# A change to a kernel

A Trainium2 kernel in raw Bass. Each change is traced through the code before it is run; then its result is given, and at the end why.

## The inputs

From the reference program:

~~~python
D_MODEL = 1024
BATCH = 1
SEQ = 256
DEPTH = 1
D_PLE = 256
HEAD_DIM = 64
ROPE_DIM = HEAD_DIM // 4
ROPE_THETA = 500000.0
N_HEADS_A = 8
N_HEADS_B = 8
WIDTH_A = N_HEADS_A * HEAD_DIM
WIDTH_B = N_HEADS_B * HEAD_DIM
N_IDX_HEADS = 8
IDX_DIM = 64
TOPK_MAX = 256
Q_BLOCK = 128
EPS = 1e-6
NEG = -1e30
SPLITS = (WIDTH_A, HEAD_DIM, HEAD_DIM, WIDTH_A,
          N_IDX_HEADS * IDX_DIM, IDX_DIM, N_IDX_HEADS,
          WIDTH_B, WIDTH_B, WIDTH_B, N_HEADS_B, WIDTH_B)
D_IN = sum(SPLITS)
DEPTH_2 = 2
N_MIXERS = 2
MEM_LEN = 256
MEM_HEADS = 4
MEM_WIDTH = MEM_HEADS * HEAD_DIM
TOK_WIDTH = D_MODEL - MEM_WIDTH
MOBA_HEADS = TOK_WIDTH // HEAD_DIM
MOBA_BLOCK = 256
MOBA_TOPK = 3
Q_CHUNK = 128
POOL_WINDOWS = (2, 4, 8, 16)
POOL_GROUPS = len(POOL_WINDOWS)
POOL_GROUP_WIDTH = TOK_WIDTH // POOL_GROUPS
D_FF = 4 * D_MODEL
ROPE_THETA_2 = 10000.0
NEG_2 = -1e30
N_POOL_LAYERS = (DEPTH_2 + 1) // 2
N_MOBA_LAYERS = DEPTH_2 // 2
_drawn_inputs = setup_inputs
def setup_inputs(seed=0):
    out = dict(first_inputs(seed))
    for name, value in second_inputs(seed + 1).items():
        if name != "x":
            out[name + "_2"] = value
    return out
def setup_inputs(seed=0):
    import zlib
    import numpy as np
    out = dict(_drawn_inputs(seed))
    spreads = {}
    factors = {'g_post': 4.299,
     'g_ple': 4.56,
     'g_mem_2': 8.0,
     'moba_q_gain_2': 8.0,
     'moba_k_gain_2': 8.0,
     'mem_q_gain_2': 8.0,
     'mem_k_gain_2': 8.0}
    for name, (base, spread) in spreads.items():
        noise = np.random.default_rng([zlib.crc32(name.encode()), seed]).standard_normal(out[name].shape)
        drawn = base * np.exp(spread * noise) if base else spread * noise
        out[name] = __import__('jax').numpy.asarray(drawn.astype(out[name].dtype))
    for name, factor in factors.items():
        out[name] = (out[name] * factor).astype(out[name].dtype)
    return out
~~~

## The kernel

This version passes the check below. Parts that the changes do not touch are left out, as marked.

~~~python
from contextlib import ExitStack
import numpy as np
import concourse.bass as bass
from concourse import mybir
ALU = mybir.AluOpType
ACT = mybir.ActivationFunctionType
AX = mybir.AxisListType
F32 = mybir.dt.float32
F32R = mybir.dt.float32r
BF16 = mybir.dt.bfloat16
P = 128
S = 256
NT = S // P
D = 1024
KT = D // P
# ... lines 16 to 18 left out
IN_BLOCKS = [(1152 + 440 * b, 440) for b in range(6)] + [(384 * b, 384) for b in range(3)]
NBLK_IN = len(IN_BLOCKS)
NBLK_LOOP = 4
CIN = IN_BLOCKS[0][1]
CB = 512
UNIT = 4 * CB
# ... lines 25 to 32 left out
TOKW = 768
# ... lines 34 to 38 left out
RAW_IN = 4
RING = 4
# ... lines 41 to 46 left out
U_GATE = U_PLE + 1
U_KV0 = U_GATE + 4
U_POOL = U_KV0 + 2
U_OUT0 = U_POOL + 4
U_FF0 = U_OUT0 + 4
U_MOBA0 = U_FF0 + 4 * FF
U_MOBA = U_MOBA0 + 2
U_OUT1 = U_MOBA + 8
# ... lines 55 to 61 stand in the diff
N_IDX = 4
N_GATES = 8
RUN1, RUN2, RUN3 = range(0, 12), range(12, 14), range(14, 22)
def kind_of(n):
    return "idx" if n < N_IDX else HEADS[2 * (n - N_IDX)][0]
def width0(n):
    return S if kind_of(n).startswith("mem") else P
def own_k(n):
# ... lines 70 to 111 left out
MOBA_AT = {piece: 256 * n for n, piece in enumerate(q for b in MOBA_BLOCKS for q in b)}
G_H = 0
G_MERGED = G_H + 4
# ... lines 115 to 127 left out
GAIN_PRE, GAIN_MIX, GAIN_MEM, GAIN_MLP, GAIN_HEAD = 0, 8, 24, 40, 56
def build(nc, a, out):
    with ExitStack() as ctx:
        def sb(name, shape, dt=F32):
            return ctx.enter_context(nc.sbuf_tensor(name, shape, dt))
        def sem(name):
            return ctx.enter_context(nc.semaphore(name))
        raw = sb("raw", [P, RAW, UNIT])
        w_hi = sb("w_hi", [P, RING, UNIT], F32R)
# ... lines 137 to 139 left out
        a_hi = sb("a_hi", [P, KT, S], F32R)
        a_lo = sb("a_lo", [P, KT, S], F32R)
# ... lines 142 to 146 left out
        k_own = sb("k_own", [P, 2, S])
        k_shared = sb("k_shared", [P, 2, S])
        memkv = sb("memkv", [P, 2, NT, CB])
        ident = sb("ident", [P, P])
# ... lines 151 to 156 left out
        gain_cols = sb("gain_cols", [P, 60])
# ... lines 158 to 175 left out
        bank = [ctx.enter_context(nc.psum_tensor(f"bank{i}", [P, 512], F32)) for i in range(8)]
        b_t, b_io, b_s0, b_s1, b_v, b_tr = bank[2], bank[3], bank[4], bank[5:7], bank[7], bank[6:8]
        b_hid = bank[4:8]
        def bank_mixed(q, t):
            return (bank[t], bank[4 + 2 * t])[q]
        def group_bank(g):
            if g - G_MLP0 in (2, 3) or g - G_MLP1 in (2, 3):
                return bank[g % 2]
            if G_TOK0 <= g < G_MLP0:
                return bank[5 + (g - G_TOK0) % 2]
            return bank[4 + g] if g < 4 else b_tr[g % 2]
# ... lines 187 to 197 left out
        pre_rows, gain_rows = memkv[0:8, 0, 0, 0:P], memkv[0:52, 0, 0, P:2 * P]
        landing = [raw[:, 0, :], raw[:, 1, :], m[:, 0:UNIT], m[:, UNIT:2 * UNIT]]
# ... lines 200 to 211 left out
        raw_landed = [sem(f"raw_landed{i}") for i in range(RAW_IN)]
        hi_ready, lo_ready, unit_used = sem("hi_ready"), sem("lo_ready"), sem("unit_used")
        free_a, free_v = sem("banks_free_a"), sem("banks_free_v")
        tr_ready, tr_hi, tr_lo = sem("tr_ready"), sem("tr_hi"), sem("tr_lo")
        x_landed, const_landed, mem_landed, p_landed, bc_landed = (sem(n) for n in (
            "x_landed", "const_landed", "mem_landed", "p_landed", "bc_landed"))
        pool_landed, x_again, out_landed = sem("pool_landed"), sem("x_again"), sem("out_landed")
        consts_made, gains_tr, gains_made = sem("consts_made"), sem("gains_tr"), sem("gains_made")
        sq_done, rstd_done = sem("sq_done"), sem("rstd_done")
        qk_tr, qk_cp, gate_tr, gate_th, gate_cp = (sem(n) for n in ("qk_tr", "qk_cp", "gate_tr", "gate_th", "gate_cp"))
        idx_acc, sel_made, zeros_made, v_made = sem("idx_acc"), sem("sel_made"), sem("zeros_made"), sem("v_made")
        rope_idx, rope_dsa = sem("rope_idx"), sem("rope_dsa")
        f_abs, f_ln, f_log, c_ready, c_made = sem("f_abs"), sem("f_ln"), sem("f_log"), sem("c_ready"), sem("c_made")
        s_ready, max_done, exp_done, p_ready, pt_ready, pt_cp_a, pt_cp_v, pv_done = (sem(n) for n in (
            "s_ready", "max_done", "exp_done", "p_ready", "pt_ready", "pt_cp_a", "pt_cp_v", "pv_done"))
# ... lines 227 to 232 stand in the diff
        d_ready, y_ready, y_made = sem("d_ready"), sem("y_ready"), sem("y_made")
        ff_relu, ff_sq, ff_hi, ff_lo, rstd_sq = sem("ff_relu"), sem("ff_sq"), sem("ff_hi"), sem("ff_lo"), sem("rstd_sq")
        head_sum, ident_made = sem("head_sum"), sem("ident_made")
        act_chain, vec_chain, pool_chain = sem("act_chain"), sem("vec_chain"), sem("pool_chain")
        class Linker:
            def __init__(self, eng, chain):
                self.eng, self.chain, self.n = eng, chain, 0
# ... lines 240 to 247 left out
        def pair_cols(pr):
# ... lines 249 to 264 left out
            src = pool[:, :, TOKW:] if lay == 0 else h_moba[:, :, MOBA_AT[9]:MOBA_AT[9] + S]
            return dict(q=src[:, :, c:c + P], k=memkv[:, lay, :, c:c + P], v=memkv[:, lay, :, S + c:S + c + P])
# ... lines 267 to 273 left out
        def k_of(n):
            return k_shared if kind_of(n) in ("idx", "dsa") else k_own
# ... lines 276 to 287 left out
        def unit_source(u):
            def cut(w, half_, c, n=CB):
                return w.rearrange("(k p) n -> p k n", p=P)[:, 4 * half_:4 * half_ + 4, c * n:c * n + n]
            if u < U_MERGE:
                c, n = IN_BLOCKS[u // 2]
                return a["w_in"][0].rearrange("(k p) n -> p k n", p=P)[:, 4 * (u % 2):4 * (u % 2) + 4, c:c + n]
            if U_MERGE <= u < U_BR:
                return cut(a["w_merge"][0], u % 2, (u - U_MERGE) // 2)
            if U_BR <= u < U_WO:
                return cut(a["w_branch_b" if u < U_BR + 2 else "w_branch_a"][0], 0, (u - U_BR) % 2)
            if U_WO <= u < U_KV1:
                return cut(a["w_out"][0], (u - U_WO) % 2, (u - U_WO) // 2)
            if u == U_PLE:
                return a["w_ple"][0].rearrange("(k p) n -> p k n", p=P)
            if U_GATE <= u < U_KV0:
                return cut(a["w_ple_gate"][0], (u - U_GATE) % 2, (u - U_GATE) // 2)
            if U_KV0 <= u < U_POOL:
                return cut(a["w_mem_kv_2"][0], u - U_KV0, 0)
            if U_POOL <= u < U_OUT0:
                return cut(a["w_in_pool_2"][0], (u - U_POOL) % 2, 1 - (u - U_POOL) // 2)
            if U_OUT0 <= u < U_FF0:
                return cut(a["w_out_2"][0], (u - U_OUT0) % 2, (u - U_OUT0) // 2)
            if U_MOBA0 <= u < U_OUT1:
                n = u - U_MOBA0
                i, j = MOBA_BLOCKS[n // 2]
                w = a["w_in_moba_2"][0].rearrange("(k p) (j n) -> p k j n", p=P, n=S)
                return w[:, 4 * (n % 2):4 * (n % 2) + 4, i:j + 1:j - i, :]
            if U_KV1 <= u < U_PLE:
                return cut(a["w_mem_kv_2"][1], u - U_KV1, 0)
            if U_OUT1 <= u < U_FF1:
                kts, c = OUT1_KTILES[(u - U_OUT1) // 2], (u - U_OUT1) % 2
                w = a["w_out_2"][1].rearrange("(k p) n -> p k n", p=P)
                return [w[:, kt:kt + 2, c * CB:c * CB + CB] for kt in kts[::2]]
            base, lay = (U_FF0, 0) if u < U_MOBA0 else (U_FF1, 1)
            r = u - base
            if r < 2:
                return cut(a["w_ff1_2"][lay], r, 0)
            i, r = divmod(r - 2, 4)
            if r < 2 and i < FF - 1:
                return cut(a["w_ff1_2"][lay], r, i + 1)
            return a["w_ff2_2"][lay].rearrange("(i k p) n -> p i k n", p=P, k=4)[:, i, :, (r % 2) * CB:(r % 2) * CB + CB]
# ... lines 329 to 333 left out
        def unit_size(u):
            return 4 * IN_BLOCKS[u // 2][1] if u < U_MERGE else UNIT
# ... lines 336 to 346 left out
        def _(sp):
            def load(u, slot, src, n):
                ahead = RAW_IN if isinstance(u, int) and u < U_MERGE else RAW
                if not isinstance(u, int) or u >= ahead:
                    sp.wait_ge(lo_ready, u - ahead + 1)
                if isinstance(src, list):
                    for j, part in enumerate(src):
                        sp.dma_start(landing[slot][:, j * 2 * CB:(j + 1) * 2 * CB].rearrange("p (k n) -> p k n", k=2), part)\
                            .then_inc(raw_landed[slot], 16)
                elif len(src.shape) == 3:
                    sp.dma_start(landing[slot][:, 0:n].rearrange("p (k n) -> p k n", k=src.shape[1]), src)\
                        .then_inc(raw_landed[slot], 16)
                else:
                    dst = landing[slot][:, 0:n].rearrange("p (k j n) -> p k j n", k=src.shape[1], j=2)
                    for j in range(2):
                        sp.dma_start(dst[:, :, j, :], src[:, :, j, :]).then_inc(raw_landed[slot], 16)
# ... lines 363 to 370 stand in the diff
                load_plain(base, base + 2)
                with sp.Fori(0, FF - 1) as i:
                    for r in range(2):
                        load(base + 2 + 4 * i + r, (base + r) % RAW,
                             w1[:, 4 * r:4 * r + 4, bass.ds(i * CB + CB, CB)], UNIT)
                    for r in range(2):
# ... lines 377 to 383 stand in the diff
            sp.wait_ge(x_half, X_FF1 + 1)
            sp.dma_start(out[0].rearrange("(t p) n -> p t n", p=P)[:, :, 0:CB], x[:, :, 0:CB]).then_inc(out_landed, 16)
            for t in range(NT):
                sp.wait_ge(x_tile, t + 1)
                sp.dma_start(out[0, t * P:(t + 1) * P, CB:D], x[:, t, CB:D]).then_inc(out_landed, 16)
            sp.wait_ge(out_landed, 16 * (1 + NT))
# ... lines 390 to 395 stand in the diff
                     (mask[:], a["c_mask"]), (tri[:], a["c_tri"]),
                     (bias_f[:], a["b_forget"][0].partition_broadcast(P)),
                     (rope_a[:], a["c_rope_a"].rearrange("c (t p) n -> p c t n", p=P)),
                     (rope_m[:], a["c_rope_m"].rearrange("c (t p) n -> p c t n", p=P)),
                     (head_gain[:, 0, :], a["moba_q_gain_2"][0].partition_broadcast(P)),
                     (head_gain[:, 1, :], a["moba_k_gain_2"][0].partition_broadcast(P)),
                     *((gain_rows[48 + 2 * i:50 + 2 * i, h * HD:h * HD + HD], a[name])
# ... lines 403 to 405 left out
            def rstd(r, count, cols, eps):
                link(gp.tensor_scalar(stat[:, 1, r, 0:cols], stat[:, 0, r, 0:cols], 1.0 / count, eps, ALU.mult, ALU.add))
# ... lines 408 to 411 left out
            gp.tensor_scalar(stat[:, 3, 0, 0:NT], stat[:, 2, 0, 0:NT], 0.5, None, ALU.mult).then_inc(half_rstd, 1)
            for dst, src in small:
                gp.dma_start(dst, src).then_inc(const_landed, 16)
            assert len(small) == N_SMALL
# ... lines 416 to 418 left out
            def rotate(c0, done):
                v = pj[:, :, c0:c0 + 9 * HD].rearrange("p t (n d) -> p t n d", d=HD)
                x1, x2 = v[:, :, :, 0:8], v[:, :, :, 8:16]
                for t in range(NT):
                    cs, sn = (rope_a[:, q, t, :].unsqueeze(1).to_broadcast([P, 9, 8]) for q in range(2))
                    for q, (src, f) in enumerate(((x1, cs), (x2, sn), (x2, cs), (x1, sn))):
                        gp.tensor_tensor(rope_t[:, q, t], src[:, t], f, ALU.mult).then_inc(*link.step())
# ... lines 426 to 446 left out
            gp.wait_ge(tr_ready, G_MERGED + 4)
# ... lines 448 to 455 left out
            def head_factor(what):
# ... lines 457 to 459 left out
                link(gp.tensor_scalar(r, hstat[:, i, 0, :], 1.0 / HD, EPS, ALU.mult, ALU.add))
# ... lines 461 to 468 left out
            def memk_norm(what):
                v = normed_heads(what)
                gp.tensor_tensor(v, v, head_factor(what), ALU.mult).then_inc(memk_made, 1)
            def norm_and_rotate(what):
# ... lines 473 to 476 left out
                if w:
                    link(gp.tensor_tensor(scaled, v, head_factor(what), ALU.mult))
                    gp.tensor_tensor(v, scaled, cos, ALU.mult).then_inc(*link.step())
                    link(gp.tensor_tensor(by_sin, scaled, sin, ALU.mult))
                else:
                    link(query_power(what))
                    link(gp.tensor_tensor(by_sin, v, sin, ALU.mult))
                    link(gp.tensor_tensor(v, v, cos, ALU.mult))
# ... lines 485 to 507 left out
            def rstd_squared(r):
                gp.wait_ge(rstd_done, r + 1)
                gp.tensor_tensor(stat[:, 3, r, 0:NT], stat[:, 2, r, 0:NT], stat[:, 2, r, 0:NT], ALU.mult).then_inc(rstd_sq, 1)
# ... lines 511 to 513 left out
            for w in range(2):
                for t in range(NT):
                    for c in range(2):
                        for h in (0, HD // 2):
                            gp.tensor_tensor(rot_tab[:, w, t, c, h:h + HD // 2], rope_m[:, c, t, :],
                                             head_gain[:, w, h:h + HD // 2], ALU.mult).then_inc(*link.step())
# ... lines 520 to 530 left out
        def _(act):
            def split(u, slot, land, n):
                act.wait_ge(raw_landed[land], 16 * landed(u))
                if u >= RING:
                    act.wait_ge(unit_used, u - RING + 2)
                act.activation(w_hi[:, slot, 0:n], landing[land][:, 0:n], ACT.Copy).then_inc(hi_ready, 1)
            def unit(u):
                v = u + LOOK
                if v < N_UNITS:
                    split(v, v % RING, land_slot(v), unit_size(v))
            def group(g, dst, k, gain=None):
                act.wait_ge(tr_ready, g + 1)
                ps = group_bank(g)
                if gain is None:
                    act.activation(dst[:, k:k + 2, :], ps[:, :].rearrange("p (k n) -> p k n", k=2), ACT.Copy)\
                       .then_inc(tr_hi, 1)
                else:
                    act.activation(dst[:, k, :], ps[:, 0:S], ACT.Copy, scale=gain_cols[:, gain + k:gain + k + 1])
                    act.activation(dst[:, k + 1, :], ps[:, S:2 * S], ACT.Copy,
                                   scale=gain_cols[:, gain + k + 1:gain + k + 2]).then_inc(tr_hi, 1)
            def groups(g0, first, dst, gain=None):
                for q in range(first, first + 2):
                    group(g0 + q, dst, 2 * q, gain)
            def squares(r, src, junk):
                for t in range(NT):
                    act.activation(junk[t], src[:, t], ACT.Square, accum_out=stat[:, 0, r, t:t + 1])\
                       .then_inc(sq_done, 1)
            def squares_half(r, c, src):
                for t in range(NT):
                    ins = act.activation(m_hi[:, t, c * CB:c * CB + CB], src[t], ACT.Square,
# ... lines 561 to 568 left out
            def scaled(dst, k, r, n=CB):
                act.wait_ge(rstd_done, r + 1)
                act.activation(dst, bank[pair_bank(k)][:, 0:n], ACT.Copy, scale=stat[:, 2, r, 0:1]).then_inc(free_a, 1)
            def evac(k):
# ... lines 573 to 576 left out
                if kind == "merge":
                    c = (k - B_MERGE) * CB
                    for t in range(NT):
                        ins = act.activation(m_sig[:, t, c:c + CB], bank[pair_bank(k) + t][:, :], ACT.Tanh,
# ... lines 581 to 607 left out
            def copy_qk(n):
                act.wait_ge(qk_tr, n + 1)
                if kind_of(n)[:3] == "mem":
                    g = GAIN_HEAD + int(kind_of(n)[3])
                    ins = act.activation(qT[:], b_io[:, 0:S], ACT.Copy, scale=gain_cols[:, g:g + 1])
                else:
                    ins = act.activation(qT[:], b_io[:, 0:S], ACT.Copy)
                if own_k(n):
                    act.wait_ge(zeros_made, 1)
                    act.activation(k_of(n)[0:HD, 0, :], b_io[0:HD, S:2 * S], ACT.Copy)
                    ins = act.activation(k_of(n)[HD:P, 1, :], b_io[HD:P, S:2 * S], ACT.Copy)
# ... lines 619 to 638 left out
            def out_hi(n):
                pr = n - N_IDX
                if pr < N_GATES:
                    act.wait_ge(pair_tmp, pr + 1)
                    act.activation(b_hi[:, pair_ktile(pr), :], gated[:], ACT.Copy).then_inc(pair_hi, 1)
                    return
                act.wait_ge(pv_done, pr + 1)
                for h in range(2):
                    rows = slice(HD * h, HD * h + HD)
                    ins = act.activation(b_hi[rows, pair_ktile(pr), :], b_v[rows, h * S:h * S + S], ACT.Copy)
# ... lines 649 to 654 left out
            def copy_pt(n):
                act.wait_ge(pt_ready, n - N_IDX + 1)
                act.activation(probT[:, 0:2 * S], b_t[:, :], ACT.Copy).then_inc(pt_cp_a, 1)
            def step(run, n):
# ... lines 659 to 671 left out
                    act.activation(nmx[:, 0, 0, :], fgt[:, 1, 0, 0:2], ACT.Exp)
                if gate_at(n) is not None:
                    gate_tanh(gate_at(n))
                if n - 2 in run and n - 2 >= N_IDX:
                    out_hi(n - 2)
                if n <= run[-1]:
                    fill(n)
# ... lines 679 to 699 stand in the diff
                    c = j + LOOK
                    act.wait_ge(raw_landed[c % RAW_IN], (i + (c // RAW_IN + 1)) * 16)
                    act.wait_ge(unit_used, i * 4 + (c - RING + 2))
                    act.activation(w_hi[:, c % RING, 0:4 * CIN], landing[c % RAW_IN][:, 0:4 * CIN], ACT.Copy)\
                       .then_inc(hi_ready, 1)
                    if j % 2:
                        act.wait_ge(unit_used, i * 4 + (j + 2))
                        act.activation(proj[:, bass.ds((i * 2 + j // 2) * CIN + IN_BLOCKS[0][0], CIN)],
                                       bank[2 * (j // 2)][:, 0:CIN], ACT.Copy, scale=stat[:, 2, 0, 0:1]).then_inc(free_a, 1)
# ... lines 709 to 719 left out
            squares_half(2, 0, [bank[pair_bank(B_WO) + t][:, :] for t in range(NT)])
# ... lines 721 to 727 left out
            squares_half(2, 1, [bank[pair_bank(B_WO + 1) + t][:, :] for t in range(NT)])
            unit(U_KV1)
            group(G_P, a_hi, 6)
# ... lines 731 to 735 left out
            for c in range(2):
                act.wait_ge(ple_block, c + 1)
                for t in range(NT):
                    ins = act.activation(e_tok[:, t, c * CB:c * CB + CB], bank[pair_bank(B_PLE + c) + t][:, :], ACT.Copy)
                ins.then_inc(free_a, 1)
            def gate_half(c):
                for t in range(NT):
                    ins = act.activation(m_hi[:, t, c * CB:c * CB + CB], bank[pair_bank(B_GATE + c) + t][:, :], ACT.Tanh,
# ... lines 744 to 766 left out
            def mlp(base, lay, r, gx, gain):
# ... lines 768 to 773 left out
                def hidden_hi(n, used, k=0):
                    act.wait_ge(ff_sq, n)
                    act.wait_ge(unit_used, used)
                    act.activation(b_hi[:, k:k + 4, :], hidden, ACT.Copy).then_inc(ff_hi, 1)
# ... lines 778 to 782 left out
                def chunk(i, peeled):
                    for r_ in range(4):
# ... lines 785 to 787 left out
                        else:
                            act.wait_ge(raw_landed[(base + c) % RAW], (i * 2 + landed(base + c)) * 16)
                            act.wait_ge(unit_used, i * 4 + (base + c - RING + 2))
                            act.activation(w_hi[:, (base + c) % RING, :], raw[:, (base + c) % RAW, :], ACT.Copy)\
                               .then_inc(hi_ready, 1)
# ... lines 793 to 808 left out
            def copy_d(q):
                act.wait_ge(d_ready, 2 * q + 1)
                act.activation(dT[:, 2 * q:2 * q + 2, 0, :], bank[0][0:GC, :].rearrange("p (g n) -> p g n", g=2), ACT.Copy)\
# ... lines 812 to 826 left out
            group(G_TOK0, b_hi, 0)
            out_hi(second)
            group(G_TOK0 + 1, b_hi, 2)
            unit(U_OUT0)
            group(G_TOK0 + 2, b_hi, 4)
# ... lines 832 to 835 left out
            mlp(U_FF0, 0, 5, G_MLP0, GAIN_MLP)
# ... lines 837 to 856 left out
        def _(dve):
# ... lines 858 to 862 left out
            def split(v):
                n = unit_size(v)
                dve.wait_ge(hi_ready, v + 1)
                dve.tensor_tensor(w_lo[:, v % RING, 0:n], landing[land_slot(v)][:, 0:n],
                                  w_hi[:, v % RING, 0:n].bitcast(F32), ALU.subtract).then_inc(lo_ready, 1)
            def group(g, hi, lo, k, gain=None):
                dve.wait_ge(tr_hi, g + 1)
                ps = group_bank(g)
                if gain is None:
                    dve.tensor_tensor(lo[:, k:k + 2, :], ps[:, :].rearrange("p (k n) -> p k n", k=2),
                                      hi[:, k:k + 2, :].bitcast(F32), ALU.subtract).then_inc(tr_lo, 1)
                else:
                    for q in range(2):
                        ins = dve.scalar_tensor_tensor(lo[:, k + q, :], ps[:, q * S:q * S + S],
                                                       gain_cols[:, gain + k + q:gain + k + q + 1],
                                                       hi[:, k + q, :].bitcast(F32), ALU.mult, ALU.subtract)
                    ins.then_inc(tr_lo, 1)
# ... lines 880 to 936 left out
            def add_half(c, b, r=None):
                for t in range(NT):
                    xs = x[:, t, c * CB:c * CB + CB]
                    if r is None:
                        ins = dve.tensor_tensor(xs, xs, bank[b + t][:, :], ALU.add)
                    else:
                        ins = dve.scalar_tensor_tensor(xs, bank[b + t][:, :], stat[:, 3, r, t:t + 1], xs, ALU.mult, ALU.add)
                ins.then_inc(x_half, 1)
            def select_round(n):
                if n == 0:
                    for c in (0, P + P):
                        ins = dve.scalar_tensor_tensor(score[:, c:c + P], mask[:], FILL, score[:, c:c + P], ALU.mult, ALU.add)
# ... lines 949 to 955 left out
                if n == TOPK // 8 - 1:
                    link(dve.tensor_scalar(sel_b[:], score[:], TAKEN / 2, NEG, ALU.is_ge, ALU.mult))
# ... lines 958 to 960 left out
            def add_scores(n):
                for t in range(NT):
                    dve.wait_ge(exp_done, 2 * n + t + 1)
                for h in range(2):
                    for t, c, w in ((0, 0, P), (1, P, S)):
                        src, w_ = prob_of(n, t)[:, h, :], wis[:, t, 2 * n + h:2 * n + h + 1]
                        if n + h == 0:
                            ins = dve.tensor_scalar(score[:, c:c + w], src, w_, None, ALU.mult)
                        else:
                            ins = dve.scalar_tensor_tensor(score[:, c:c + w], src, w_, score[:, c:c + w], ALU.mult, ALU.add)
# ... lines 971 to 974 left out
            def maxima(n):
                pr = n - N_IDX
                for t in range(NT):
                    dve.wait_ge(s_ready, 2 * n + t + 1)
                    link(dve.tensor_reduce(mx[:, pr, t, :], logits_of(n, t), AX.X, ALU.max))
                    if pr < N_GATES:
                        ins = dve.tensor_scalar(nmx[:, pr, t, :], mx[:, pr, t, :], -SCALE, None, ALU.mult)
                    else:
                        if kind_of(n)[:3] == "mem":
                            dve.wait_ge(memq_made, int(kind_of(n)[3]) + 1)
                        ins = dve.scalar_tensor_tensor(nmx[:, pr, t, :], mx[:, pr, t, :], -1.0, query_factor(n, t),
                                                       ALU.mult, ALU.mult)
                    ins.then_inc(max_done, 1)
            def normalise(n):
                pr = n - N_IDX
                for t in range(NT):
                    dve.wait_ge(exp_done, 2 * n + t + 1)
                    link(dve.reciprocal(prec[:, pr, t], psums[:, pr, t]))
                    for h in range(2):
                        p_h = prob_of(n, t)[:, h, :]
                        ins = dve.tensor_scalar(p_h, p_h, prec[:, pr, t, h:h + 1], None, ALU.mult)
                ins.then_inc(p_ready, 1)
            def gate_product(n):
# ... lines 998 to 1002 left out
                for h in range(2):
                    rows = slice(HD * h, HD * h + HD)
                    ins = dve.scalar_tensor_tensor(gated[rows], b_v[rows, h * S:h * S + S], 0.5, gate_s[rows],
                                                   ALU.mult, ALU.mult)
# ... lines 1007 to 1020 left out
            def gate_sum(g):
# ... lines 1022 to 1024 left out
                dve.scalar_tensor_tensor(gate_s[:], gate_t[:], 1.0, b_t[:, 0:S], ALU.add, ALU.mult).then_inc(gate_cp, 1)
            def copy_pt(n):
                src, dst = second_keys(n)
                dve.wait_ge(pt_ready, n - N_IDX + 1)
                dve.tensor_copy(probT[:, dst], src).then_inc(pt_cp_v, 1)
# ... lines 1030 to 1059 left out
            def forget_input():
# ... lines 1061 to 1064 left out
                link(dve.tensor_scalar(fgt[:, 4], fgt[:, 0], -1.0, None, ALU.mult))
                dve.tensor_tensor(fgt[:, 1], fgt[:, 0], fgt[:, 4], ALU.min).then_inc(f_abs, 1)
                link(dve.tensor_scalar(fgt[:, 5], fgt[:, 0], 0.0, None, ALU.min))
                link(dve.tensor_tensor(pick_b[:], ident[:, 0:8], ident[:, 32:40], ALU.add))
                link(dve.tensor_tensor(pick_b[:], pick_b[:], ident[:, 64:72], ALU.add))
# ... lines 1070 to 1076 left out
            def forget_sums():
                dve.wait_ge(c_ready, 1)
                dve.tensor_copy(gain_cols[:, 8:60], b_t[:, S:S + 52]).then_inc(*link.step())
                link(dve.tensor_scalar(c_rest, b_t[:, 0:S], -1.0 / SCALE, None, ALU.mult))
                dve.tensor_tensor(gain_cols[:, GAIN_HEAD:GAIN_HEAD + 2], gain_cols[:, GAIN_HEAD:GAIN_HEAD + 2],
                                  gain_cols[:, GAIN_HEAD + 2:GAIN_HEAD + 4], ALU.mult).then_inc(*link.step())
                link(dve.tensor_copy(c_b[:], c_rest))
                link(dve.tensor_tensor(c_rest, c_rest, c_b[:], ALU.subtract))
                link(dve.tensor_copy(c_next, c_rest))
                dve.tensor_copy(c_b[32:64], c_next[32:64])
                dve.tensor_tensor(c_b[64:P], c_rest[64:P], c_next[64:P], ALU.subtract).then_inc(c_made, 1)
            for zero in (k_own, k_shared):
                ins = dve.memset(zero[:], 0.0)
            ins.then_inc(zeros_made, 1)
            dve.sem_inc(free_v, 2)
# ... lines 1092 to 1100 stand in the diff
            dve.wait_ge(rstd_done, 1)
            with dve.Fori(0, NBLK_LOOP // 2) as i:
                for j in range(4):
                    c = j + LOOK
                    dve.wait_ge(hi_ready, i * 4 + (c + 1))
                    dve.tensor_tensor(w_lo[:, c % RING, 0:4 * CIN], landing[c % RAW_IN][:, 0:4 * CIN],
                                      w_hi[:, c % RING, 0:4 * CIN].bitcast(F32), ALU.subtract).then_inc(lo_ready, 1)
                    if j % 2:
                        dve.wait_ge(unit_used, i * 4 + (j + 2))
                        dve.tensor_scalar(proj[:, bass.ds((i * 2 + j // 2) * CIN + (DIN + IN_BLOCKS[0][0]), CIN)],
                                          bank[2 * (j // 2) + 1][:, 0:CIN], stat[:, 2, 0, 1:2], None, ALU.mult)\
# ... lines 1112 to 1115 left out
            link(dve.tensor_scalar(wis[:], pj[:, :, WI:WI + 8], IDX_SCALE, None, ALU.mult))
            for n in steps_of(RUN1):
                step(RUN1, n)
            for c in range(2):
                cols = slice(c * CB, c * CB + CB)
                unit_ = U_BR + 2 + c
                if c:
                    unit(U_BR + 3)
                    groups(G_MERGED, 0, a_hi, a_lo)
# ... lines 1125 to 1127 left out
                for t in range(NT):
                    ins = dve.scalar_tensor_tensor(tok[:, t, cols], m_sig[:, t, cols], 1.0,
                                                   bank[pair_bank(B_BR + 2 + c) + t][:, :], ALU.add, ALU.mult)
# ... lines 1131 to 1134 left out
            groups(G_MERGED, 2, a_hi, a_lo)
# ... lines 1136 to 1142 left out
            group(G_P, a_hi, a_lo, 6)
            dve.wait_ge(rstd_done, 3)
            dve.wait_ge(x_again, 16)
            for c in range(2):
                cols = slice(c * CB, c * CB + CB)
                for t in range(NT):
                    ins = dve.scalar_tensor_tensor(m_hi[:, t, cols], bank[pair_bank(B_WO + c) + t][:, :],
                                                   stat[:, 2, 2, t:t + 1], gain_bc[:, cols], ALU.mult, ALU.mult)
# ... lines 1151 to 1153 left out
            def gated_half(c):
                cols = slice(c * CB, c * CB + CB)
                dve.wait_ge(free_a, freed(B_GATE + c, "a"))
                dve.scalar_tensor_tensor(e_tok[:, :, cols], m_hi[:, :, cols], 1.0, e_tok[:, :, cols], ALU.add, ALU.mult)\
# ... lines 1158 to 1161 left out
            groups(G_X, 0, a_hi, a_lo)
# ... lines 1163 to 1165 left out
            groups(G_X, 2, a_hi, a_lo)
# ... lines 1167 to 1175 left out
            for t in range(NT):
                ins = dve.tensor_tensor(tok[:, t, :], e_tok[:, t, :], gain_bc[:], ALU.mult)
            link(ins)
            dve.wait_ge(rstd_done, 4)
            for c in range(2):
                cols = slice(c * CB, c * CB + CB)
                for t in range(NT):
                    ins = dve.scalar_tensor_tensor(x[:, t, cols], tok[:, t, cols], stat[:, 2, 3, t:t + 1], x[:, t, cols],
                                                   ALU.mult, ALU.add)
                ins.then_inc(x_half, 1)
            unit(U_KV0)
            groups(G_MIX0, 0, a_hi, a_lo, GAIN_MIX)
# ... lines 1188 to 1191 left out
            def mlp(base, lay, gx, gain):
                def hidden_square(n):
                    dve.wait_ge(ff_relu, n * 4)
                    dve.tensor_tensor(hidden, hidden, hidden, ALU.mult).then_inc(ff_sq, 1)
# ... lines 1196 to 1199 left out
                groups(gx, 2, a_hi, a_lo, gain)
# ... lines 1201 to 1203 left out
                def chunk(i, peeled):
                    for r in range(4):
# ... lines 1206 to 1208 left out
                        else:
                            dve.wait_ge(hi_ready, i * 4 + (base + c + 1))
                            dve.tensor_tensor(w_lo[:, (base + c) % RING, :], raw[:, (base + c) % RAW, :],
                                              w_hi[:, (base + c) % RING, :].bitcast(F32), ALU.subtract).then_inc(lo_ready, 1)
# ... lines 1213 to 1225 left out
            def out_projection(u, k, gx, gain):
# ... lines 1227 to 1231 left out
                groups(gx, 0, a_hi, a_lo, gain)
# ... lines 1233 to 1235 left out
            groups(G_MIX0, 2, a_hi, a_lo, GAIN_MIX)
# ... lines 1237 to 1241 left out
            def copy_d(q):
                dve.wait_ge(d_ready, 2 * q + 2)
                dve.tensor_copy(dT[:, 2 * q:2 * q + 2, 1, :], bank[1][0:GC, :].rearrange("p (g n) -> p g n", g=2))\
                   .then_inc(d_copied_v, 1)
            def scale_mixed(q):
                cols = slice(q * 2 * GW, q * 2 * GW + 2 * GW)
                dve.wait_ge(y_ready, q + 1)
                for t in range(NT):
                    ins = dve.tensor_tensor(tok[:, t, cols], bank_mixed(q, t)[:, 0:2 * GW], gain_bc[:, cols], ALU.mult)
# ... lines 1251 to 1267 left out
            group(G_TOK0, b_hi, b_lo, 0)
            scale_mixed(1)
            out_lo(second)
            group(G_TOK0 + 1, b_hi, b_lo, 2)
            group(G_TOK0 + 2, b_hi, b_lo, 4)
            out_projection(U_OUT0, B_OUT0, G_MLP0, GAIN_MLP)
            mlp(U_FF0, 0, G_MLP0, GAIN_MLP)
            groups(G_MIX1, 0, a_hi, a_lo, GAIN_MIX + 8)
            block_done(U_MOBA0 - 1)
            add_half(1, 2, 5)
            groups(G_MIX1, 2, a_hi, a_lo, GAIN_MIX + 8)
# ... lines 1279 to 1295 left out
            groups(G_MLP1, 0, a_hi, a_lo, GAIN_MLP + 8)
# ... lines 1297 to 1299 left out
            for t in range(NT):
                dve.wait_ge(tile_done, t + 1)
                xs = x[:, t, CB:D]
                dve.scalar_tensor_tensor(xs, bank[2 + t][:, :], stat[:, 3, 7, t:t + 1], xs, ALU.mult, ALU.add)\
                   .then_inc(x_tile, 1)
        @block.tensor
        def _(pe):
            def product(u, slot, hi, lo, k0, banks, first, last, n=CB, kts=4, col=0, used=True, mid=(), ks=None):
                pe.wait_ge(lo_ready, u + 1)
                pitch = n if kts == 4 else D
                for k in ks or range(kts):
# ... lines 1311 to 1314 left out
                    for t in range(NT):
                        ts = slice(t * P, t * P + P)
                        for q, (xa, wa) in enumerate(((hi, w_hi), (hi, w_lo), (lo, w_hi))):
# ... lines 1318 to 1322 left out
            def product_by_tiles(u, hi, lo, k0, banks):
                pe.wait_ge(lo_ready, u + 1)
                for t in range(NT):
                    ts = slice(t * P, t * P + P)
                    for k in range(4):
                        w = slice(k * CB, k * CB + CB)
                        for q, (xa, wa) in enumerate(((hi, w_hi), (hi, w_lo), (lo, w_hi))):
                            ins = pe.matmul(banks[t][:, :], xa[:, k0 + k, ts], wa[:, u % RING, w],
# ... lines 1331 to 1341 stand in the diff
                            ins = pe.matmul(banks[t][:, 0:n], xa[:, k0 + k, t * P:t * P + P], wa[:, u, k * n:k * n + n],
                                            start=k0 + k + q == 0, stop=k0 + k == D // P - 1 and q == 2)
                ins.then_inc(unit_used, 1)
            def blocks_read(k):
                pe.wait_ge(free_a, freed(k, "a"))
                pe.wait_ge(free_v, freed(k, "v"))
            def banks_free(k):
                before = [j for j in range(k) if pair_bank(j) == pair_bank(k)]
                blocks_read(before[-1] if before else -1)
            def banks_of(k):
                return bank[pair_bank(k):pair_bank(k) + 2]
# ... lines 1353 to 1357 left out
            def group(g, src, k):
                if g >= 4:
                    pe.wait_ge(tr_lo, g - 1)
                ps = group_bank(g)
                for kk in range(2):
                    for t in range(NT):
                        ins = pe.transpose(ps[:, kk * S + t * P:kk * S + t * P + P],
                                           src[:, t, (k + kk) * P:(k + kk) * P + P], ident[:])
                ins.then_inc(tr_ready, 1)
            def groups(g0, src, q, ready, count):
                def work():
                    pe.wait_ge(ready, count)
                    group(g0 + (0 if g0 == G_P else q), src, 2 * q if g0 != G_P else 0)
# ... lines 1371 to 1378 left out
            def lower(g0, src, ready, count):
                return {2: groups(g0, src, 0, ready, count), 3: groups(g0, src, 1, ready, count)}
            def upper(g0, src, ready, count):
                return ({0: split_by(g0, 0), 2: both(split_by(g0, 1), groups(g0, src, 2, ready, count)),
                         3: groups(g0, src, 3, ready, count)},
                        {0: split_by(g0, 2), 2: split_by(g0, 3)})
            def qk_parts(n):
# ... lines 1386 to 1402 left out
                for i, what in enumerate(("q", "k") if own_k(n) else ("q",)):
                    for t in range(NT):
                        ins = pe.transpose(b_io[:, i * S + t * P:i * S + t * P + P], cols[what][:, t], ident[:])
                ins.then_inc(qk_tr, 1)
            def gate_part(g):
# ... lines 1408 to 1411 left out
                src = pair_cols(g)["gate"]
                for t in range(NT):
                    ins = pe.transpose(b_t[:, t * P:t * P + P], src[:, t], ident[:])
# ... lines 1415 to 1446 left out
            def transposes(n):
# ... lines 1448 to 1454 left out
                for h in range(2):
                    for t in range(NT):
                        pe.transpose(b_t[:, h * S + t * P:h * S + t * P + P], prob_of(n, t)[:, h, 0:P], ident[:])
# ... lines 1458 to 1460 left out
                for h in range(2):
                    for i, t in enumerate(range(NT) if w0 == S else (1,)):
                        ins = pe.transpose(second[:, h, i * P:i * P + P], prob_of(n, t)[:, h, P:S], ident[:])
# ... lines 1464 to 1480 left out
            def one_fill(fill_, mid=()):
# ... lines 1482 to 1489 left out
                hi, lo = (b_hi, b_lo) if kind in ("brb", "out") else (a_hi, a_lo)
# ... lines 1491 to 1498 left out
            def step(run, n):
# ... lines 1500 to 1516 left out
                for fill_ in fill_of(n):
                    one_fill(fill_)
                if n == 2:
                    pe.wait_ge(f_log, 1)
                    pe.matmul(b_t[:, 0:S], f_rep[:, 0], tri[:], start=True, stop=False)
                    pe.matmul(b_t[:, P:S], f_rep[:, 1], tri[:, 0:P], start=False, stop=True)
                    pe.transpose(b_t[:, S:S + 52], gain_rows, ident[0:52, 0:52]).then_inc(c_ready, 1)
# ... lines 1524 to 1533 stand in the diff
                for r in range(2):
                    pe.wait_ge(free_a, i * 2 + (r + 1))
                    pe.wait_ge(free_v, i * 2 + (r + 1))
                    for half_ in range(2):
                        j = 2 * r + half_
                        if j < by_terms:
                            product_by_terms(j, a_hi, a_lo, 4 * half_, bank[2 * r:2 * r + 2], CIN)
                        else:
                            product(i * 4 + j, j, a_hi, a_lo, 4 * half_, bank[2 * r:2 * r + 2], half_ == 0, half_ == 1, CIN)
# ... lines 1543 to 1546 left out
            dense(2 * NBLK_LOOP, NBLK_LOOP, a_hi, a_lo, ((), first_parts(RUN1[0], NBLK_LOOP - 1)))
# ... lines 1548 to 1555 left out
            dense(U_WO, B_WO, a_hi, a_lo, upper(G_MERGED, tok, merged, 2))
            dense(U_WO + 2, B_WO + 1, a_hi, a_lo, tuple({1: groups(G_MEM1, tok, 2 * r, mem_landed, 16),
# ... lines 1558 to 1561 left out
            for c in range(2):
                banks_free(B_PLE + c)
                product(U_PLE, U_PLE % RING, a_hi, a_lo, 6, banks_of(B_PLE + c), True, True, CB, 2, c * CB, used=False,
# ... lines 1565 to 1571 left out
            dense(U_GATE, B_GATE, a_hi, a_lo, mids)
            dense(U_GATE + 2, B_GATE + 1, a_hi, a_lo, ((), {0: groups(G_MEM0, tok, 2, mem_landed, 16),
# ... lines 1574 to 1577 left out
            def mlp(base, lay, gx, x_before, after):
                def up(u, half_, slot, mid=(), read=None):
                    pe.wait_ge(lo_ready, u + 1)
                    for k in range(4):
                        if k in mid:
                            mid[k]()
                        for f in range(4):
# ... lines 1585 to 1587 left out
                            for q, (wa, xa) in enumerate(((w_hi, a_hi), (w_hi, a_lo), (w_lo, a_hi))):
# ... lines 1589 to 1595 left out
                def chunk(i, first, last):
# ... lines 1597 to 1601 left out
                    for c in range(2):
                        if last and c and base == U_FF1:
                            product_by_tiles(N_UNITS - 1, b_hi, b_lo, 4, bank[2:4])
                            continue
                        u, slot = (base + 4 * FF - 2 + c, (base + 4 * FF - 2 + c) % RING) if last else (i * 4 + (base + 4 + c), s[2 + c])
                        product(u, slot, b_hi, b_lo, 4 if last else 0, bank[2 * c:2 * c + 2], first, last,
# ... lines 1608 to 1612 left out
            dense(U_POOL, B_POOL, a_hi, a_lo, upper(G_MIX0, x, x_half, X_PLE + 2))
            def pooled(q):
                for c in range(2):
                    if q:
                        pe.wait_ge(d_copied_v if c else d_copied_a, q)
                    for i in range(2):
                        g = 2 * q + i
                        cols = slice(g * GW + c * GC, g * GW + c * GC + GC)
                        out = bank[c][0:GC, i * S:i * S + S]
# ... lines 1622 to 1633 left out
            product(U_POOL + 2, (U_POOL + 2) % RING, a_hi, a_lo, 0, banks_of(B_POOL + 1), True, False,
                    mid={2: lambda: qk_parts(first)})
            product(U_POOL + 3, (U_POOL + 3) % RING, a_hi, a_lo, 4, banks_of(B_POOL + 1), False, True,
# ... lines 1637 to 1657 left out
            mlp(U_FF0, 0, G_MLP0, X_OUT0, lower(G_MIX1, x, x_half, X_FF0 + 1))
            dense(U_MOBA0, B_MOBA0, a_hi, a_lo, upper(G_MIX1, x, x_half, X_FF0 + 2))
            dense(U_MOBA, B_MOBA, a_hi, a_lo)
            banks_free(B_MOBA + 1)
            product(U_MOBA + 2, (U_MOBA + 2) % RING, a_hi, a_lo, 0, banks_of(B_MOBA + 1), True, False,
# ... lines 1663 to 1676 left out
_CONSTANTS = ["c_ident", "c_mask", "c_tri", "c_rope_a", "c_rope_m", "c_band"]
_INS = ["x", "p", "w_in", "b_forget", "w_branch_a", "w_branch_b", "w_merge", "w_out", "g_pre", "g_post", "w_ple",
# ... lines 1679 to 1681 left out
def constants():
# ... lines 1683 to 1691 left out
    return {
        "c_ident": np.eye(P, dtype=f),
# ... lines 1694 to 1712 left out
~~~

## The check

Each version is built for the chip and then run in the instruction-level simulator with its race detector on. The run must end, and the outputs must be finite and agree with the reference within bounds. A version can fail by a data race, a semaphore race, a deadlock, NaN or inf, wrong values, a read of memory that it has not written, or a refusal by the build. The simulator fills memory that was never written with NaN and refuses most reads of bytes that still belong to an earlier tile. The race detector takes semaphore waits and drains, with what follows from them, as order. Queue order serves between TensorE's matmuls and transposes, except in the row-tile case below; on another engine it does not order a compute instruction's write after an earlier compute instruction's read, whatever the distance. It also counts as data races, when nothing orders them, two engines on one PSUM bank and 32-partition quadrant, reads included; two matmuls from different row tiles of one tiling mode into one bank and quadrant; and two Pool instructions in which different Q7 cores both read or both write the same 16 partitions, the cores being counted from each operand's start partition. A wait on an engine's compute instruction covers its earlier compute instructions. Most reads of SBUF or PSUM bytes last written under another tensor's name are refused, padding included.

## Change 1, to the kernel above

~~~diff
--- before.py
+++ after.py
@@ -55,7 +55,6 @@
 U_FF1 = U_OUT1 + 4
 N_UNITS = U_FF1 + 4 * FF
 N_SMALL = 15
-N_EARLY = 2
 HEADS = [("fox", j) for j in range(8)] + [("dsa", j) for j in range(8)] + [("mem0", j) for j in range(4)] \
     + [("mem1", j) for j in range(4)] + [("moba", j) for j in range(12)]
 N_PAIRS = len(HEADS) // 2
@@ -227,6 +226,7 @@
         pair_tmp, pair_hi, pair_lo = sem("pair_tmp"), sem("pair_hi"), sem("pair_lo")
         memk_made, memq_made, moba_made = sem("memk_made"), sem("memq_made"), sem("moba_made")
         early_landed, half_rstd, x_half = sem("early_landed"), sem("half_rstd"), sem("x_half")
+        half_landed, half_ready, pre_landed = sem("half_landed"), sem("half_ready"), sem("pre_landed")
         tile_done, x_tile = sem("tile_done"), sem("x_tile")
         merged, x_post, z_made = sem("merged"), sem("x_post"), sem("z_made")
         ple_block, d_copied_a, d_copied_v = sem("ple_block"), sem("d_copied_a"), sem("d_copied_v")
@@ -363,8 +363,17 @@
             def load_plain(first, last):
                 for u in range(first, last):
                     load(u, land_slot(u), unit_source(u), unit_size(u))
-            for t in range(NT):
-                sp.dma_start(x[:, t, :], a["x"][0, t * P:(t + 1) * P, :]).then_inc(x_landed, 16)
+            def load_x(c):
+                for t in range(NT):
+                    sp.dma_start(x[:, t, c * CB:c * CB + CB], a["x"][0, t * P:(t + 1) * P, c * CB:c * CB + CB])\
+                        .then_inc(x_landed, 16)
+            def load_first(k, landed_):
+                sp.dma_start(landing[0][:, k * CIN:(k + 2) * CIN].rearrange("p (k n) -> p k n", k=2),
+                             unit_source(0)[:, k:k + 2, :]).then_inc(landed_, 16)
+            load_x(0)
+            load_first(0, half_landed)
+            load_first(2, raw_landed[0])
+            load_x(1)
             def mlp(base, lay):
                 w1 = a["w_ff1_2"][lay].rearrange("(k p) n -> p k n", p=P)
                 w2 = a["w_ff2_2"][lay].rearrange("(i k p) n -> p i k n", p=P, k=4)
@@ -377,7 +386,7 @@
                         src = w2[:, bass.ds(i, 1), :, r * CB:r * CB + CB].rearrange("p i k n -> p (i k) n")
                         load(base + 4 + 4 * i + r, (base + r) % RAW, src, UNIT)
                 load_plain(base + 4 * FF - 2, base + 4 * FF)
-            load_plain(0, U_FF0)
+            load_plain(1, U_FF0)
             mlp(U_FF0, 0)
             load_plain(U_MOBA0, U_FF1)
             mlp(U_FF1, 1)
@@ -390,6 +399,7 @@
         @block.gpsimd
         def _(gp):
             link = Linker(gp, pool_chain)
+            gp.dma_start(pre_rows, a["g_pre"][0].rearrange("(k p) -> k p", p=P)).then_inc(pre_landed, 16)
             small = [(gain_rows[0:16, :], a["g_mix_2"].rearrange("l (k p) -> (l k) p", p=P)),
                      (gain_rows[16:32, :], a["g_mem_2"].rearrange("l (k p) -> (l k) p", p=P)),
                      (gain_rows[32:48, :], a["g_mlp_2"].rearrange("l (k p) -> (l k) p", p=P)),
@@ -679,21 +689,21 @@
                 if n - 1 in run and n - 1 >= N_IDX:
                     copy_pt(n - 1)
                 late_unit(n)
-            early = [(ident[:], a["c_ident"]), (pre_rows, a["g_pre"][0].rearrange("(k p) -> k p", p=P))]
-            assert len(early) == N_EARLY
-            for dst, src in early:
-                act.dma_start(dst, src).then_inc(early_landed, 16)
+            act.dma_start(ident[:], a["c_ident"]).then_inc(early_landed, 16)
             act.sem_inc(free_a, 2)
-            act.wait_ge(early_landed, 16 * N_EARLY)
+            act.wait_ge(early_landed, 16)
             act.activation(ident_b[:], ident[:], ACT.Copy).then_inc(ident_made, 1)
             act.wait_ge(gains_made, 1)
-            group(G_H, a_hi, 0, GAIN_PRE)
+            act.wait_ge(half_landed, 16)
+            act.activation(w_hi[:, 0, 0:2 * CIN], landing[0][:, 0:2 * CIN], ACT.Copy).then_inc(half_ready, 1)
+            act.wait_ge(tr_hi, 1)
             group(G_H + 1, a_hi, 2, GAIN_PRE)
-            split(0, 0, 0, unit_size(0))
+            act.wait_ge(raw_landed[0], 16)
+            act.activation(w_hi[:, 0, 2 * CIN:4 * CIN], landing[0][:, 2 * CIN:4 * CIN], ACT.Copy).then_inc(hi_ready, 1)
             groups(G_H, 2, a_hi, GAIN_PRE)
             split(1, 1, 1, unit_size(1))
+            split(2, 2, 2, unit_size(2))
             squares(0, x, [tok[:, t] for t in range(NT)])
-            split(2, 2, 2, unit_size(2))
             act.wait_ge(rstd_done, 1)
             with act.Fori(0, NBLK_LOOP // 2) as i:
                 for j in range(4):
@@ -1092,9 +1102,14 @@
             dve.wait_ge(gains_tr, 1)
             dve.tensor_copy(gain_cols[:, 0:8], b_t[:, 0:8]).then_inc(gains_made, 1)
             dve.wait_ge(gains_made, 1)
+            dve.wait_ge(tr_ready, G_H + 1)
+            for k in range(2):
+                ins = dve.tensor_scalar(a_hi[:, k, :], group_bank(G_H)[:, k * S:k * S + S],
+                                        gain_cols[:, GAIN_PRE + k:GAIN_PRE + k + 1], None, ALU.mult)
+            ins.then_inc(tr_hi, 1)
             group(G_H, a_hi, a_lo, 0, GAIN_PRE)
+            group(G_H + 1, a_hi, a_lo, 2, GAIN_PRE)
             split(0)
-            group(G_H + 1, a_hi, a_lo, 2, GAIN_PRE)
             groups(G_H, 2, a_hi, a_lo, GAIN_PRE)
             split(1)
             split(2)
@@ -1331,11 +1346,17 @@
                                             start=False, stop=k == 3 and q == 2)
                     ins.then_inc(tile_done, 1)
             def product_by_terms(u, hi, lo, k0, banks, n):
-                pe.wait_ge(hi_ready, u + 1)
+                pe.wait_ge(*((hi_ready, u + 1) if u else (half_ready, 1)))
                 for q, (xa, wa, split_of_x) in enumerate(((hi, w_hi, tr_hi), (lo, w_hi, tr_lo), (hi, w_lo, None))):
                     if q == 2:
                         pe.wait_ge(lo_ready, u + 1)
                     for k in range(4):
+                        if u == 0 and q == 0 and k == 2:
+                            pe.wait_ge(hi_ready, 1)
+                        if u == 0 and q == 1 and k == 0:
+                            pe.wait_ge(x_landed, 32 * NT)
+                            for g in range(2, 4):
+                                group(G_H + g, x, 2 * g)
                         if split_of_x is not None and k % 2 == 0:
                             pe.wait_ge(split_of_x, G_H + (k0 + k) // 2 + 1)
                         for t in range(NT):
@@ -1524,10 +1545,14 @@
                 if n - 1 in run and n - 1 >= N_IDX:
                     transposes(n - 1)
             pe.sem_inc(unit_used, 1)
-            pe.wait_ge(early_landed, 16 * N_EARLY)
+            pe.wait_ge(zeros_made, 1)
+            for _ in range(4):
+                pe.matmul(bank[7][:, 0:S], k_own[:, 0, 0:P], k_shared[:, 0, :], start=True, stop=True)
+            pe.wait_ge(early_landed, 16)
+            pe.wait_ge(pre_landed, 16)
             pe.transpose(b_t[:, 0:8], pre_rows, ident[0:8, 0:8]).then_inc(gains_tr, 1)
             pe.wait_ge(x_landed, 16 * NT)
-            for g in range(4):
+            for g in range(2):
                 group(G_H + g, x, 2 * g)
             pe.wait_ge(gains_made, 1)
             def in_pair(i, by_terms):
~~~

### Trace

1. Hunks, in order.
 - `N_EARLY` goes; sems `half_landed`, `half_ready`, `pre_landed` are added.
 - SP: x is loaded by column halves, four DMAs on `x_landed`. Unit 0 is loaded by two DMAs, on `half_landed` and `raw_landed[0]`. `load_plain` starts at 1.
 - Pool: `pre_rows` (in `memkv`) is now loaded by a Pool DMA on `pre_landed`.
 - ACT: only `ident` is on `early_landed`. Group 0's high copy goes, unit 0 is rounded in two halves, and `split(2)` moves before `squares`.
 - DVE: writes `a_hi[:, 0:2]` from bank 4 and increments `tr_hi`; `split(0)` moves after group 1.
 - PE `product_by_terms`: `half_ready` for u = 0, `hi_ready` at k == 2, transposes of groups 2 and 3 placed between terms 0 and 1.
 - PE start: four zero matmuls into bank 7, new waits, only groups 0 and 1 transposed up front.

2. Unit 0's bytes. `load_first(0, half_landed)` fills `landing[0][:, 0:880]` (CIN = 440), and `load_first(2, raw_landed[0])` fills 880:1760. Together they cover 4·440 = 1760 elements, the old `unit_size(0)`. `unit_source(0)[:, k:k+2, :]` has shape [128, 2, 440], matching the destination. Does `raw_landed[0]` still count 16 for unit 0? It does, from one DMA. Unit 4 is the next in landing slot 0, and its load waits on `lo_ready` at 4 − 4 + 1 = 1, after ACT's wait of 16 and DVE's `split(0)`. The DMAs of units 0 and 4 are not in flight together on that semaphore.

3. ACT's halves. The first copy waits `half_landed` 16 and increments `half_ready`; the second waits `raw_landed[0]` 16 and increments `hi_ready` to 1. DVE's `split(0)` reads all 1760 elements of `landing[0]` and `w_hi` after `hi_ready` 1. That wait covers ACT's earlier half, and through ACT's wait the first DMA. PE reads columns of k = 0, 1 after `half_ready` and k = 2, 3 after `pe.wait_ge(hi_ready, 1)`. Ordered.

4. `tr_hi` now has two incrementing engines. Could ACT's increment meet the wait meant for DVE's? ACT runs `act.wait_ge(tr_hi, 1)` before group 1, so 0→1 is DVE's alone, and 2, 3, 4 are ACT's. DVE's own `group(G_H, ...)` waits `tr_hi` 1 before reading `a_hi` back, which orders its read after its write. No ambiguity here.

5. DVE operand legality: `tensor_scalar` has one PSUM input, bank 4, a [128, 1] fp32 scalar from `gain_cols`, and a 4-byte SBUF output. The waits on `gains_made` and `tr_ready` 1 precede it. ACT no longer reads bank 4 for group 0, and PE has moved on to bank 5. Bank 5 is read by ACT first, then by DVE after `tr_hi` 2. No bank is shared at one time.

6. Zero matmuls. `k_own[:, 0, 0:P]` and `k_shared[:, 0, :]` are memset by DVE, with `zeros_made` on the second memset, and PE waits for it. The output is 256 fp32 columns of bank 7 with `start=True`. Group 3 later transposes over bank 7 on the same PE queue. `copy_qk` writes `k_own` only after `qk_tr`, a later PE increment. The DVE memsets come before its wait on `gains_tr`, so PE is not stuck.

7. Small loads. `pre_rows` is read after `pre_landed` 16, by its only DMA; `ident` after `early_landed` 16, by its only DMA. The other `gain_rows` DMAs land in other columns of `memkv` on another semaphore. Each wait names a full, single source.

8. Deadlock? PE transposes groups 0 and 1, waits `gains_made`, then runs unit 0 term 0: `half_ready` 1, `tr_hi` 1, `hi_ready` 1, `tr_hi` 2. ACT reaches `hi_ready` after `tr_ready` 2 only. Then PE waits `x_landed` 64 and raises `tr_ready` to 3 and 4; `tr_lo` 1 and 2 come from DVE before `split(0)`; term 2 waits `lo_ready` 1. Unit 1 needs `hi_ready` 2, which follows ACT's groups 2 and 3. Nothing is circular. The transposes go to banks 6 and 7 while the accumulation stays open in banks 0 and 1, so its `start` state is untouched.

9. ACT's `split(2)` before `squares`: u = 2 < RING, so there is no `unit_used` wait, and it needs only its load. `squares` reads all of x after ACT's wait of `tr_ready` 4, which follows PE's wait of 64. Ordered.

10. `x_landed`. SP issues `load_x(0)`: t = 0 and t = 1, columns 0:512, 16 each. Then come `load_first` twice, and `load_x(1)`: t = 0 and t = 1, columns 512:1024, 16 each on the same semaphore. No `sp.wait_ge` stands between these six DMAs, so all four x loads may be in flight together, counting to 64. PE then does `pe.wait_ge(x_landed, 16 * NT)`, that is 32, and transposes columns 0:256 and 256:512 of both tiles. Which increments meet 32?

11. Both first-half DMAs can, but so can one first-half and one second-half DMA, or both second-half DMAs, or partial counts of all four. Does one queue order them? The Trainium skill's DMA page states that completion is not FIFO per issuing engine, and that two in-flight DMAs sharing a semaphore let a wait pass on the later DMA's early engine completions. It asks for one semaphore per in-flight slot. The old code had only two DMAs on `x_landed` and waited for all 32; the new one waits for part of a running total.

12. Does another wait in front of it cover the first half? PE's preceding waits are `unit_used`'s own increment, `zeros_made`, `early_landed`, `pre_landed`: none derives from an x load. `half_landed`, which SP issues after `load_x(0)`, is not waited on by PE there. The wait of 64 before groups 2 and 3 is sound but comes later. So the value 32 is ambiguous, and the transposes of groups 0 and 1 are not ordered after the writes of `x[:, :, 0:512]`.

13. Weighing. The remaining new accesses close by their semaphores. The fault is the partial wait on `x_landed`, met on PE near the start, at the first read of x. Its direct form is a wait that different increments can meet; the unordered read of x is its consequence. Values in the simulator may well be right, yet the detector is expected to object. Whether the left-out lines hold another use of `x_landed` does not alter this. The forecast is a semaphore race.

Verdict before the run: it fails with a semaphore race (chance of passing: 10 in 100).

### Result

The version failed with a semaphore race.

~~~text
SemaphoreRace: PE (I-2725) waits for semaphore $112 x_landed >= 32, which can be met by SP (I-52) (incremented it to 16), SP (I-53) (incremented it to 32) and also by SP (I-56) (incremented it to 48), SP (I-57) (incremented it to 64): on hardware the wait may pass after either.
~~~

## Trying a fix

Steps 10 to 12 found this fault. I-52 and I-53 are `load_x(0)`, I-56 and I-57 `load_x(1)`; PE I-2725 is `pe.wait_ge(x_landed, 16 * NT)`, that is 32. The column halves need separate semaphores, so that each wait names a complete count.

~~~diff
--- before.py
+++ after.py
@@ -228,4 +228,5 @@
         early_landed, half_rstd, x_half = sem("early_landed"), sem("half_rstd"), sem("x_half")
         half_landed, half_ready, pre_landed = sem("half_landed"), sem("half_ready"), sem("pre_landed")
+        x_right_landed = sem("x_right_landed")
         tile_done, x_tile = sem("tile_done"), sem("x_tile")
         merged, x_post, z_made = sem("merged"), sem("x_post"), sem("z_made")
@@ -367,5 +368,5 @@
                 for t in range(NT):
                     sp.dma_start(x[:, t, c * CB:c * CB + CB], a["x"][0, t * P:(t + 1) * P, c * CB:c * CB + CB])\
-                        .then_inc(x_landed, 16)
+                        .then_inc(x_right_landed if c else x_landed, 16)
             def load_first(k, landed_):
                 sp.dma_start(landing[0][:, k * CIN:(k + 2) * CIN].rearrange("p (k n) -> p k n", k=2),
@@ -1355,5 +1356,5 @@
                             pe.wait_ge(hi_ready, 1)
                         if u == 0 and q == 1 and k == 0:
-                            pe.wait_ge(x_landed, 32 * NT)
+                            pe.wait_ge(x_right_landed, 16 * NT)
                             for g in range(2, 4):
                                 group(G_H + g, x, 2 * g)
~~~

Each semaphore now receives exactly two increments of 16, and PE waits for all 32: `x_landed` before groups 0 and 1, `x_right_landed` before groups 2 and 3. PE passes both waits before `tr_ready` reaches 4, so `squares` stays covered. The patch takes one more semaphore. A left-out wait on `x_landed` would now cover the left columns only, and a second fault may have been hidden. Those risks look modest beside the plain cure. Chance of passing: 82 in 100.

The patched version passed the check.

The run confirms that the patched version meets the check; it was not run on a chip. The patch cures the fault: each column half now has a full count of its own. It gives up no overlap in the printed lines. Another place to mend is PE's first x wait, raised to `32 * NT`, which would lose the early start of groups 0 and 1.

## Why change 1 failed

The rule behind the message is that a wait for at least a count must not be able to pass on an increment that it did not count. Such an increment is safe when it is ordered after the wait, or after the increments that the wait counted; those of `load_x(1)` are ordered after neither. Before the change, two DMAs used `x_landed` and the wait took their whole count.

A chip is exposed too: the Trainium skill's DMA page reports stale reads on trn2, in one test program, where two DMAs in flight shared a semaphore and a wait could pass on the later one's early increments. This kernel on a chip was not run.

The trace in hindsight. Steps 10 and 11 decided it, and step 12 rightly closed the escape through another wait.

Step 12 is false in one phrase: "PE's preceding waits are `unit_used`'s own increment". `pe.sem_inc(unit_used, 1)` is no wait; the waits printed before the first wait on `x_landed` are on `zeros_made`, `early_landed` and `pre_landed`. The conclusion stands, since none of these follows from an x load.

The patched version keeps the half loads of unit 0, the DVE write of `a_hi`, the zero matmuls and the interleaved transposes, so its pass shows that the check finds no fault in these.

To carry over. When several DMAs increment one semaphore and a consumer waits for part of the total, check whether increments that the wait does not count can supply that count. If they can, order them after the wait or after the counted increments, wait for the whole total, or give the part its own semaphore.
